# A change to a kernel

A Trainium2 kernel in raw Bass. Each change is traced through the code before it is run; then its result is given, and at the end why.

## The inputs

From the reference program:

~~~python
D_MODEL = 1024
BATCH = 1
SEQ = 512
DEPTH = 1
N_META = 16
BLOCK = 128
N_PAD = BLOCK - N_META
EPS = 1e-6
N_BRANCH = 4
SB_DIM = 64
SB_HEADS = D_MODEL // 128
SB_W = SB_HEADS * SB_DIM
RET_QK = 64
RET_V = 128
RET_HEADS = D_MODEL // 256
RET_QK_W = RET_HEADS * RET_QK
RET_V_W = RET_HEADS * RET_V
RW_DIM = 64
RW_HEADS = D_MODEL // 128
RW_W = RW_HEADS * RW_DIM
RW_W_LORA = 64
RW_A_LORA = 64
RW_V_LORA = 32
RW_G_LORA = 128
RW_IN = 3 * RW_W + RW_W_LORA + RW_A_LORA + RW_G_LORA
RW_LN_EPS = 64e-5
SW_DIM = 64
SW_QH = D_MODEL // 128
SW_KVH = SW_QH // 4
SW_G = SW_QH // SW_KVH
SW_Q_W = SW_QH * SW_DIM
SW_KV_W = SW_KVH * SW_DIM
WINDOW = 128
D_FF = 4 * D_MODEL
IN_SIZES = (SB_W, SB_W, SB_W,
            RET_QK_W, RET_QK_W, RET_V_W, RET_V_W,
            RW_IN,
            SW_Q_W, SW_KV_W, SW_KV_W,
            N_BRANCH * D_MODEL)
N_IN = 3 * SB_W + 2 * RET_QK_W + 2 * RET_V_W + RW_IN + SW_Q_W + 2 * SW_KV_W + N_BRANCH * D_MODEL
def setup_inputs(seed: int = 0) -> dict:
    key = jax.random.key(seed)
    keys = list(jax.random.split(key, 40))
    f32 = jnp.float32
    D = D_MODEL
    def nrm(shape, scale):
        return jax.random.normal(keys.pop(), shape, f32) * scale
    def gain(shape):
        return 1.0 + nrm(shape, 0.05)
    return {
        'x': nrm((BATCH, SEQ, D), 1.0),
        'meta': nrm((N_META, D), 1.0),
        'norm1_g': gain((DEPTH, D)),
        'w_in': nrm((DEPTH, D, N_IN), D ** -0.5),
        'rw_mu': jax.random.uniform(keys.pop(), (DEPTH, RW_IN), f32),
        'rw_w0': jax.random.uniform(keys.pop(), (DEPTH, RW_W), f32, -6.0, -1.0),
        'rw_w2': nrm((DEPTH, RW_W_LORA, RW_W), 0.5 * RW_W_LORA ** -0.5),
        'rw_a0': nrm((DEPTH, RW_W), 0.5),
        'rw_a2': nrm((DEPTH, RW_A_LORA, RW_W), 0.5 * RW_A_LORA ** -0.5),
        'rw_g2': nrm((DEPTH, RW_G_LORA, RW_W), RW_G_LORA ** -0.5),
        'rw_kk': 1.0 + nrm((DEPTH, RW_W), 0.1),
        'rw_ka': 1.0 + nrm((DEPTH, RW_W), 0.1),
        'rw_rk': nrm((DEPTH, RW_HEADS, RW_DIM), 0.1),
        'rw_ln_g': gain((DEPTH, RW_W)),
        'rw_ln_b': nrm((DEPTH, RW_W), 0.02),
        'rw_v0': nrm((DEPTH - 1, RW_W), 0.5),
        'rw_v1': nrm((DEPTH - 1, D, RW_V_LORA), D ** -0.5),
        'rw_v2': nrm((DEPTH - 1, RW_V_LORA, RW_W), 0.5 * RW_V_LORA ** -0.5),
        'sw_qn_g': gain((DEPTH, SW_DIM)),
        'sw_kn_g': gain((DEPTH, SW_DIM)),
        'sw_sink': nrm((DEPTH, SW_QH), 0.5),
        'p_sb': nrm((DEPTH, SB_W, D), SB_W ** -0.5),
        'p_ret': nrm((DEPTH, RET_V_W, D), RET_V_W ** -0.5),
        'p_rw': nrm((DEPTH, RW_W, D), RW_W ** -0.5),
        'p_sw': nrm((DEPTH, SW_Q_W, D), SW_Q_W ** -0.5),
        'w_o': nrm((DEPTH, D, D), D ** -0.5),
        'norm2_g': gain((DEPTH, D)),
        'w_up': nrm((DEPTH, D, D_FF), D ** -0.5),
        'w_down': nrm((DEPTH, D_FF, D), 0.5 * D_FF ** -0.5),
    }
def setup_inputs(seed=0):
    import zlib
    import numpy as np
    out = dict(_drawn_inputs(seed))
    spreads = {}
    factors = {'rw_w2': 8.0,
     'rw_kk': 2.827,
     'rw_ln_g': 4.39,
     'rw_ln_b': 8.0,
     'sw_qn_g': 8.0,
     'sw_kn_g': 8.0,
     'sw_sink': 8.0,
     'norm2_g': 2.855}
    for name, (base, spread) in spreads.items():
        noise = np.random.default_rng([zlib.crc32(name.encode()), seed]).standard_normal(out[name].shape)
        drawn = base * np.exp(spread * noise) if base else spread * noise
        out[name] = __import__('jax').numpy.asarray(drawn.astype(out[name].dtype))
    for name, factor in factors.items():
        out[name] = (out[name] * factor).astype(out[name].dtype)
    return out
~~~

## The kernel

This version passes the check below. Parts that the changes do not touch are left out, as marked.

~~~python
from contextlib import ExitStack
import numpy as np
import concourse.bass as bass
from concourse import mybir
ALU = mybir.AluOpType
ACT = mybir.ActivationFunctionType
AX = mybir.AxisListType
F32 = mybir.dt.float32
F32R = mybir.dt.float32r
P = 128
D = 1024
KD = D // P
T = 512
NB = T // P
N_META = 16
MB = 32
L = MB + T
# ... lines 18 to 21 left out
HD = 64
SBH = 8
# ... lines 24 to 38 left out
SB_E = 3
# ... lines 40 to 154 left out
CONST_AT, _o = {}, 0
for _k, _v in CONSTS.items():
    CONST_AT[_k] = (_o, _v.shape[1])
# ... lines 158 to 166 left out
SBUF_BASE, SBUF_END, LINE = 16512, 229248, 128
def build(nc, x, meta, weights, lora, consts, params, gain, out):
    with ExitStack() as ctx:
        cursor = [SBUF_BASE]
        def place(name, shape, dt=F32, at=None):
            size = 4 * int(np.prod(shape[1:]))
            size = (size + LINE - 1) // LINE * LINE
            if at is None:
                at = cursor
            t = nc.alloc_sbuf_tensor_at(name, shape, dt, offset=at[0])
            at[0] += size
            assert at[0] <= SBUF_END, (name, at[0])
            return t
# ... lines 180 to 196 left out
        at = [region]
# ... lines 198 to 204 left out
        at = [region]
        sb_q = place("sb_q", [P, 4, T], at=at)
        sb_k = place("sb_k", [P, 4, L], at=at)
# ... lines 208 to 213 left out
        SG = place("rw_sig_g", [P, L], at=at)
# ... lines 215 to 218 left out
        WA = place("rw_wa", [P, L], at=at)
# ... lines 220 to 222 left out
        at = [mix_at]
# ... lines 224 to 235 left out
        at = [max(at[0], prep_end)]
        stage = place("stage", [P, 2, L], at=at)
        at = [mix_at]
        post = {k: place("rwp_" + k, [P, T], at=at) for k in ("sq", "rs", "bon")}
        top = SBUF_END - 4 * (2 * T + KD * T + KD * T + 2 * 4 * T)
        at = [top + 4 * 2 * T]
        gate_t = place("gate_t", [P, KD, T], at=at)
        merged = place("merged", [P, KD, T], at=at)
# ... lines 244 to 250 stand in the diff
        sb_vm = place("sb_vm", [MB, T], at=at)
        sb_kmd = place("sb_kmd", [P, 4, P], at=at)
        sb_vmd = place("sb_vmd", [P, SBH, HD], at=at)
        sb_e0 = place("sb_e0", [P, SB_N], at=at)
        sb_s_lo = place("sb_s_lo", [P, SB_N], F32R, at=[at[0]])
        sb_s = place("sb_s", [P, SB_N], at=at)
        sb_cs_lo = place("sb_cs_lo", [P, SBW[1] + SBW[2]], F32R, at=[at[0]])
        sb_cs = place("sb_cs", [P, SBW[1] + SBW[2]], at=at)
        sb_cs_hi = place("sb_cs_hi", [P, SBW[1] + SBW[2]], F32R, at=at)
# ... lines 260 to 265 stand in the diff
        assert at[0] >= sb_end_at, (at[0], sb_end_at)
        ret_in_at = at[0]
        sb_e1_at = [ret_in_at]
        sb_e = [sb_e0] + [place(f"sb_e{i}", [P, SB_N], at=sb_e1_at) for i in range(1, SB_E)]
        assert sb_e1_at[0] <= top
# ... lines 271 to 273 left out
        assert at[0] <= top
        at = [region]
        rg = place("ret_g", [P, 4, T], at=at)
        ro_at = at[0]
        ro = place("ret_o", [P, RETH, T], at=at)
        rth = place("ret_th", [P, 4, T], at=[ro_at])
# ... lines 280 to 286 left out
        at = [region]
# ... lines 288 to 294 left out
        at = [max(at[0], ret_end)]
        dq = place("sw_q", [P, 4, T], at=at)
        dk = place("sw_k", [P, L], at=at)
        dv = place("sw_v", [P, NB, P], at=at)
        assert at[0] <= ret_in_at
        dk2 = place("sw_k2", [P, 2, L], at=[ret_in_at])
        table_at = SBUF_BASE + 4 * CONST_AT["rw_mask"][0]
        assert [k for k in CONSTS][3:6] == ["rw_mask", "levels", "scan_keep"] and \
            CONST_AT["suffix"][0] - CONST_AT["rw_mask"][0] >= 2 * L
        dsq = place("sw_sq", [P, 2, L], at=[table_at])
        assert at[0] <= top
        at = [region]
# ... lines 307 to 313 left out
        pst = ctx.enter_context(nc.psum_tensor("pst", [P, 8, 512], F32))
        def scratch(name, shape):
            return nc.dram_tensor("wait_" + name, shape, F32).ap()
        spill = {"rgate": scratch("gate", (P, KD, T)), "bq": scratch("ret_q", (P, 2, T)),
                 "bk": scratch("ret_k", (P, 2, L)), "bv": scratch("ret_v", (P, NB, T)),
                 "bvm": scratch("ret_vm", (MB, T)), "bg": scratch("ret_g", (P, 4, T)),
                 "dq": scratch("sw_q", (P, 4, T)), "dk": scratch("sw_k", (P, L)),
                 "dv": scratch("sw_v", (P, NB, P)), "dvm": scratch("sw_vm", (MB, P))}
# ... lines 322 to 327 stand in the diff
        hi_ready = sem("hi_ready")
        lo_ready = sem("lo_ready")
# ... lines 330 to 335 left out
        hhi_ready = sem("hhi_ready")
        hlo_ready = sem("hlo_ready")
# ... lines 338 to 344 stand in the diff
        lg_ready, e_ready, rw_elem = sem("lg_ready"), sem("e_ready"), sem("rw_elem")
        tok_done, tok_act, tok_dve = sem("tok_done"), sem("tok_act"), sem("tok_dve")
# ... lines 347 to 365 left out
        ret_g_in, ret_v_in = sem("ret_g_in"), sem("ret_v_in")
        out_done = sem("out_done")
# ... lines 368 to 374 stand in the diff
            sem("z_done"), sem("z_ln"), sem("z_sp"), sem("z_spm"), sem("z_arg"),
# ... lines 376 to 388 stand in the diff
        ysw_ready = sem("ysw_ready")
# ... lines 390 to 394 left out
        def C(name, lo=0, hi=None, rows=P):
            a, n = CONST_AT[name]
# ... lines 397 to 407 left out
        def halves(row):
            return row.rearrange("p (a b) -> p a b", a=2)
# ... lines 410 to 412 left out
        def h_parts(b):
            if b == NB:
                return [(pst[:, 1, 0:KD * MB].rearrange("p (k c) -> p k c", k=KD), (slice(0, KD), slice(0, MB)), 3)]
            cols, n = slice(MB + P * b, MB + P * b + P), [1, 4, 6, 8][b]
            return [(pst[:, h_bank(b, i), :].rearrange("p (k c) -> p k c", k=4), (slice(4 * i, 4 * i + 4), cols), n + i)
# ... lines 418 to 422 left out
        def emptied(n):
# ... lines 424 to 428 left out
            if kind == "down":
                half, (c, kk) = a, b
# ... lines 431 to 437 stand in the diff
            return [(slice(CH * i, CH * i + CH), MB + P * (b - 1) + CH * i, CH) for i in range(2)]
# ... lines 439 to 445 left out
        def all_out(kind, job):
            return emptied(JOB_NO[job])
# ... lines 448 to 582 left out
        def _(pool):
# ... lines 584 to 597 left out
            def sb_values():
                pool.wait_ge(pool_step, 1)
                pool.wait_ge(*emptied(JOB_NO[("av", 1, 0)]))
                for h in range(SBH):
                    q = MB * (h % 4)
                    pool.dma_start(sb_vmd[q:q + MB, h, :], sb_vm[:, HD * h:HD * h + HD]).then_inc(sb_vmd_ready, 16)
# ... lines 604 to 606 left out
            def sb_mask(h):
                pool.wait_ge(z_sp, 2 * h + 1)
                keep_later(sb_s[:, 0:P].unsqueeze(1), 1).then_inc(z_spm, 1)
                pool.wait_ge(z_sp, 2 * h + 2)
                keep_later(sb_s[:, T:T + P].unsqueeze(1), 1)
                keep_later(diag23(sb_s), 2).then_inc(z_spm, 1)
            def sb_amask(h):
                e = sb_e[h % SB_E]
                pool.wait_ge(z_a, 2 * h + 2)
# ... lines 616 to 671 left out
        def _(act):
            steps = [0]
            def link(ins):
                ins.then_inc(act_step, 1)
                steps[0] += 1
                act.wait_ge(act_step, steps[0])
# ... lines 678 to 692 left out
            def token_scale(b):
# ... lines 694 to 697 left out
                A(rs0[0:r, b:b + 1], rs0[0:r, b:b + 1], ACT.Exp, scale=-0.5).then_inc(rs_ready, 1)
# ... lines 699 to 716 left out
            act.wait_ge(par_ready, 4)
            def c_copy(i):
# ... lines 719 to 722 left out
                A(halves(cbuf[:, i % 3, 1:L + 1]), pair(job_slot(n)), ACT.Copy).then_inc(c_copied, 1)
                after_job(n)
            def rw_prep(t):
# ... lines 726 to 739 left out
                A(tt["E1"][:], tt["LG"][:], ACT.Exp).then_inc(e_ready, 1)
                A(tt["E2"][:], tt["LGX"][:], ACT.Exp).then_inc(e_ready, 1)
                A(tt["E3"][:], tt["LG"][:], ACT.Exp, scale=-1.0).then_inc(e_ready, 1)
# ... lines 743 to 746 left out
                A(tt["RN"][:], tt["RN"][:], ACT.Exp, scale=-0.5, bias=float(10 * np.log(2.0))).then_inc(rn_ready, 1)
# ... lines 748 to 759 left out
            def spill_job(n):
# ... lines 761 to 765 left out
                func, scale, rows, to = ACT.Copy, 1.0, P, spill[kind]
# ... lines 767 to 770 left out
                else:
                    n_ = T
                    if kind == "rgate":
                        func, scale, dst = ACT.Tanh, 0.5, to[:, b, :]
                    elif kind in ("bv", "dv"):
                        n_ = 2 * P if kind == "bv" else P
                        cols = slice(n_ * a, n_ * a + n_)
                        if b:
                            dst = to[:, b - 1, cols]
                        else:
                            rows, dst = MB, spill[kind + "m"][:, cols]
                    else:
                        dst = to[:, a, :]
                    src, buf_in = one[0:rows, 0:n_], buf[0:rows, 0:n_]
                A(buf_in, src, func, scale=scale).then_inc(spill_copied, 1)
# ... lines 786 to 788 left out
            def reload_early():
                act.wait_ge(yl_ready, 4)
# ... lines 791 to 796 stand in the diff
                act.dma_start(rq[:], spill["bq"]).then_inc(ret_qk_in, 16)
                act.dma_start(rvm[:], spill["bvm"]).then_inc(ret_qk_in, 16)
                act.dma_start(rg[:], spill["bg"]).then_inc(ret_g_in, 16)
                act.dma_start(rv[:], spill["bv"]).then_inc(ret_v_in, 16)
                for tile, name in ((dq, "dq"), (dk, "dk"), (dv, "dv")):
                    act.dma_start(tile[:], spill[name]).then_inc(sw_in, 16)
            def job(n):
# ... lines 804 to 806 left out
                if kind in ("aq", "ak", "gate", "up") + SPILLED:
# ... lines 808 to 811 left out
                if kind == "aq":
                    A(sb_q[:, a, :], one, ACT.Copy, scale=float(HD) ** -0.5).then_inc(job_out[kind], 1)
                elif kind == "ak":
                    A(halves(sb_k[:, a, :]), two, ACT.Copy).then_inc(job_out[kind], 1)
                elif kind == "gate":
# ... lines 817 to 819 left out
                    if b % 4 == 3:
                        use_tables("exp_and_others")
                        act.wait_ge(job_out[kind], i + 1)
                        A(gate_t[:, b - 3:b + 1], gate_t[:, b - 3:b + 1], ACT.Tanh, scale=0.5).then_inc(gate_tanh, 1)
# ... lines 824 to 835 left out
            def sb_meta(grp):
                act.wait_ge(zm_done, grp + 1)
                link(A(sb_em[:], pst[:, 7, :], ACT.Abs))
# ... lines 839 to 851 stand in the diff
                e0, e1 = sb_pieces(sb_e[h % SB_E])
                act.wait_ge(z_done, 2 * h + 1)
# ... lines 854 to 863 stand in the diff
                act.wait_ge(z_spm, 2 * h + 2)
                A(sb_s_hi[1][:], sb_s[:, T:SB_N], ACT.Copy).then_inc(s_hi, 1)
                act.wait_ge(cs_ready, h + 1)
                A(sb_cs_hi[:], sb_cs[:], ACT.Copy).then_inc(cs_split, 1)
            def sb_arg(h):
                e0, e1 = sb_pieces(sb_e[h % SB_E])
# ... lines 870 to 876 stand in the diff
            def sb_end(grp):
                for t in (2 * grp, 2 * grp + 1):
                    act.wait_ge(o_done, t + 1)
                    if t == 0:
                        assert PIECES[piece[0]][0] >= y_free(BRANCH_SB)
                        act.wait_ge(dense_done, y_free(BRANCH_SB))
                    A(y_hi[:, t, :], pst[:, 1 + 2 * (t % 2), :], ACT.Copy).then_inc(yh_ready, 1)
# ... lines 884 to 890 stand in the diff
                    act.wait_ge(ro_done, b)
                    A(ro[:, :, P * (b - 1):P * b], pst[:, 7 if b % 2 else 1, :].rearrange("p (h i) -> p h i", h=RETH),
# ... lines 893 to 898 left out
            def ret_norm(h):
                act.wait_ge(rss_done, h + 1)
                link(A(rsq[:, h % 2, :], pst[:, 4 + h % 2, :], ACT.Ln, scale=-1.0 / P, bias=EPS))
                A(rsq[:, h % 2, :], rsq[:, h % 2, :], ACT.Exp, scale=-0.5).then_inc(rrs_ready, 1)
                act.wait_ge(ry_ready, h + 1)
                if h == 0:
                    assert PIECES[piece[0]][0] >= y_free(BRANCH_RET)
                    act.wait_ge(dense_done, y_free(BRANCH_RET))
                A(y_hi[:, h, :], ro[:, h, :], ACT.Copy).then_inc(yh_ready, 1)
            def sw_square(i):
# ... lines 909 to 911 left out
                if i >= 2:
                    act.wait_ge(dn_ready, i - 1)
                A(dsq[:, i % 2, 0:n], src, ACT.Square).then_inc(dsq_ready, 1)
            def sw_norm(i):
                sq = dsq[:, i % 2, 0:T if i else L]
                act.wait_ge(dss_done, i + 1)
# ... lines 918 to 922 left out
                A(sq, sq, ACT.Exp, scale=-0.5).then_inc(drs_ready, 1)
            def sw_keys():
                act.wait_ge(dn_ready, 1)
                act.wait_ge(ro_done, NB)
                for kv in range(2):
                    own, other = slice(HD * kv, HD * kv + HD), slice(HD - HD * kv, P - HD * kv)
                    act.dma_start(dk2[other, kv, :], dk[own, :]).then_inc(dk2_in, 16)
# ... lines 930 to 933 left out
            def sw_probs(i):
                st = dst_[:, i % 2]
                act.wait_ge(dmx_ready, i + 1)
                A(st[:, 2, :], st[:, 2, :], ACT.Exp).then_inc(dexp_ready, 1)
# ... lines 938 to 944 left out
            def sw_out(i):
                b, kv = i // 2, i % 2
                act.wait_ge(do_done, i + 1)
                o = pst[:, 6, P:3 * P].rearrange("p (t q) -> p t q", t=2)
                if i < YSW_STEPS:
                    A(ysw[:, 2 * kv:2 * kv + 2, P * b:P * b + P], o, ACT.Copy).then_inc(ysw_ready, 1)
# ... lines 951 to 954 left out
                A(y_hi[:, 2 * kv:2 * kv + 2, P * b:P * b + P], o, ACT.Copy).then_inc(yh_ready, 1)
# ... lines 956 to 963 left out
            def merge_tile(k):
# ... lines 965 to 967 left out
                A(x_hi[:, k, :], merged[:, k, :], ACT.Copy, scale=0.5).then_inc(m_hi, 1)
            def norm2(b):
                if b == 0:
                    act.wait_ge(m_lo, KD)
                act.wait_ge(*all_out("wo", ("wo", 3, b)))
                link(A(h2n[:, b, :], x2[:, b, :], ACT.Square, accum_out=ss2[:, 0, b:b + 1]))
                link(A(ss2[:, 1, b:b + 1], ss2[:, 0, b:b + 1], ACT.Ln, scale=1.0 / D, bias=EPS))
                A(ss2[:, 1, b:b + 1], ss2[:, 1, b:b + 1], ACT.Exp, scale=-0.5).then_inc(rs2_ready, 1)
            def norm2_turn(b):
                for k in range(KD):
                    if k % 4 == 0:
                        act.wait_ge(h2t_done, 2 * b + k // 4 + 1)
                    A(x_hi[:, k, P * b:P * b + P], norm2_psum(b, k), ACT.Copy, scale=PAR("norm2_g", k))\
                        .then_inc(h2hi_ready, 1)
# ... lines 982 to 990 stand in the diff
            nc.scalar.preload_act_table_set("exp_and_others")
            pieces(RW_PREP_FILL[1])
            for b, (n, c0) in enumerate(rw_blocks):
# ... lines 994 to 1000 left out
                for l in range(levels_of[b]):
                    for g in range(2 if l else 0):
                        act.wait_ge(c1_done[g], level0[b] - b + l)
                        for to, at_, hs, bank in by_parity(b, g):
                            last = A(C1[to, hs, 0:m], two(pst[at_, bank, 0:128])[:, :, 0:m], ACT.Copy)
# ... lines 1006 to 1032 left out
            for t in range(4):
                act.wait_ge(postv_done, t + 1)
                link(A(post["rs"][:], pst[:, 7 - 4 * (t % 2), :], ACT.Ln, scale=1.0 / HD, bias=RW_LN_EPS))
                A(post["rs"][:], post["rs"][:], ACT.Exp, scale=-0.5).then_inc(postr_ready, 1)
# ... lines 1037 to 1047 left out
        def _(dve):
            steps = [0]
            def link(ins):
                ins.then_inc(dve_step, 1)
                steps[0] += 1
                dve.wait_ge(dve_step, steps[0])
# ... lines 1054 to 1077 left out
            V.tensor_scalar(half_wa[:], par[:, a:a + 8], 0.5, None, ALU.mult).then_inc(par_ready, 1)
            a, _ = PARAM_AT["rw_ka"]
            V.tensor_scalar(one_minus_ka[:], par[:, a:a + 4], -1.0, 1.0, ALU.mult, ALU.add).then_inc(par_ready, 1)
            V.tensor_scalar(gain_q[:], PAR("qn", 0), float(HD) ** -0.5, None, ALU.mult).then_inc(par_ready, 1)
            V.memset(cbuf[:, :, 0:1], 0.0).then_inc(par_ready, 1)
            def c_mix(i, dst):
                dve.wait_ge(c_copied, i + 1)
                cur = cbuf[:, i % 3, 1:L + 1]
                link(V.tensor_tensor(cdif[:], cbuf[:, i % 3, 0:L], cur, ALU.subtract))
                V.scalar_tensor_tensor(out=dst, in0=cdif[:], scalar=PAR("rw_mu", PHASE_C[i][1]), in1=cur,
                                       op0=ALU.mult, op1=ALU.add).then_inc(c_mixed, 1)
# ... lines 1089 to 1096 stand in the diff
                c_mix(2 + 3 * t, kt)
                V.tensor_scalar(KKR, kt, PAR("rw_kk", t), None, ALU.mult).then_inc(kkr_ready, 1)
# ... lines 1099 to 1103 left out
                link(V.tensor_scalar(LAM, LAM, 1.0, -0.5 * float(np.exp(-0.5)), ALU.add, ALU.mult))
                link(V.tensor_tensor_scan(LG, C("scan_keep"), LAM, 0.0, ALU.mult, ALU.add))
                V.tensor_tensor(LGX, LG, LAM, ALU.subtract).then_inc(lg_ready, 1)
                dve.wait_ge(lora_act, 2 * t + 2)
                link(V.tensor_scalar(AA, AA, 1.0, 0.5, ALU.add, ALU.mult))
                link(V.tensor_scalar(T1, AA, PAR("rw_ka", t), one_minus_ka[:, t:t + 1], ALU.mult, ALU.add))
                link(V.tensor_tensor(kt, kt, T1, ALU.mult))
# ... lines 1111 to 1113 left out
                V.tensor_scalar(halves(RN), pst[:, 4:6, 0:HL], 1e-24, None, ALU.max).then_inc(kkclamped, 1)
# ... lines 1115 to 1134 left out
            def job(n):
# ... lines 1136 to 1147 left out
                elif kind == "proj":
# ... lines 1149 to 1152 left out
                    if a == br_order[0]:
                        V.scalar_tensor_tensor(out=merged[:, b, :], in0=gate_t[:, b, :], scalar=1.0, in1=one,
                                               op0=ALU.add, op1=ALU.mult).then_inc(job_out[kind], 1)
                    else:
                        link(V.scalar_tensor_tensor(out=one, in0=gate_t[:, b, :], scalar=1.0, in1=one,
                                                    op0=ALU.add, op1=ALU.mult))
                        V.tensor_tensor(merged[:, b, :], one, merged[:, b, :], ALU.add).then_inc(job_out[kind], 1)
                elif kind == "wo":
                    dve.wait_ge(x2_in, 16)
                    dst = x2[:, b, 2 * P * a:2 * P * a + 2 * P]
                    V.tensor_tensor(dst, pst[:, 2 * s, 0:2 * P], dst, ALU.add).then_inc(job_out[kind], 1)
                elif kind == "up":
# ... lines 1165 to 1167 left out
                    link(V.tensor_tensor(q, r, r, ALU.mult))
                    dve.wait_ge(u_hi_ready, i + 1)
                    V.tensor_tensor(u_lo[:, b, :], q, u_hi[:, b, :].bitcast(F32), ALU.subtract).then_inc(u_lo_ready, 1)
                elif kind == "down":
                    c, kk = b
                    if kk == FH // 2 - 1:
                        dve.wait_ge(dense_done, n + 1)
                        for blk in range(NB):
                            dst = x2[:, blk, T * c:T * c + T]
                            V.tensor_tensor(dst, pst[:, down_bank(c, blk), :], dst, ALU.add)\
                                .then_inc(job_out["down"], 1)
            def sb_keys():
                dve.wait_ge(zeros_ready, 3)
                dve.wait_ge(*all_out("ak", ("ak", 3, 0)))
# ... lines 1182 to 1188 stand in the diff
                                       op1=ALU.add).then_inc(zm_sp, 1)
            def sb_soft(h):
                e = sb_e[h % SB_E]
                dve.wait_ge(z_ln, 2 * h + 1)
# ... lines 1193 to 1205 stand in the diff
                link(V.tensor_tensor(cs2[:, P:], s2[:, P:], s3, ALU.add))
                V.tensor_tensor(cs1[:, P:], s1[:, P:], cs2, ALU.add).then_inc(cs_ready, 1)
                dve.wait_ge(cs_ready, h + 1)
                dve.wait_ge(s_hi, 2 * h + 3)
                V.tensor_tensor(sb_s_lo[:, T:SB_N], sb_s[:, T:SB_N], sb_s_hi[1][:].bitcast(F32), ALU.subtract)\
# ... lines 1211 to 1218 left out
            def ret_gate():
                dve.wait_ge(ret_qk_in, 48)
                for t in range(2):
                    V.tensor_tensor(rqd[:, t, :].rearrange("p (b i) -> p b i", b=NB),
# ... lines 1223 to 1229 stand in the diff
                dve.wait_ge(rkt_done, b + 1)
                V.tensor_tensor(rkd[0:n], pst[0:n, 4, 0:2 * P].rearrange("p (h d) -> p h d", h=RETH),
# ... lines 1232 to 1239 left out
            def ret_out(b):
                if b < NB:
# ... lines 1242 to 1246 left out
                    for h in range(RETH):
                        r = slice(HD * (h % 2), HD * (h % 2) + HD)
                        V.scalar_tensor_tensor(out=rsz[r, h, :], in0=rsz[r, h, :], scalar=RET_CHUNK_DECAY[h],
                                               in1=pst[r, 4, 2 * P + P * (h // 2):3 * P + P * (h // 2)],
                                               op0=ALU.mult, op1=ALU.add).then_inc(rstate, 1)
                    dve.wait_ge(rstate, 4 * b + 4)
            def ret_norm(h):
                y = ro[:, h, :]
                dve.wait_ge(rrs_ready, h + 1)
                link(V.tensor_tensor(y, y, rsq[:, h % 2, :], ALU.mult))
                V.scalar_tensor_tensor(out=y, in0=y, scalar=0.5, in1=rg[:, h, :], op0=ALU.mult, op1=ALU.mult)\
# ... lines 1258 to 1260 left out
            def sw_norm(i):
                dve.wait_ge(drs_ready, i + 1)
                y = dq[:, i - 1, :] if i else dk[:]
                V.scalar_tensor_tensor(out=y, in0=y, scalar=gain_q[:] if i else PAR("kn", 0),
                                       in1=dsq[:, i % 2, 0:T if i else L], op0=ALU.mult, op1=ALU.mult)\
                    .then_inc(dn_ready, 1)
            def sw_keys():
                dve.wait_ge(dn_ready, 1)
# ... lines 1269 to 1275 stand in the diff
                st, sc = dst_[:, i % 2], dsc[:, i % 2]
                if i >= 2:
                    dve.wait_ge(dpt_done, i - 1)
                dve.wait_ge(ds_done, i + 1)
                for j in range(4):
                    slope = 2.0 ** (-8.0 * (4 * kv + j + 1) / SWH)
                    V.scalar_tensor_tensor(out=sc[:, j, MB:w], in0=C("sw_bias", MB if b else MB + P, MB + 2 * P),
                                           scalar=slope, in1=pst[:, 4 + j % 2, 2 * P * (j // 2):2 * P * (j // 2) + w - MB],
                                           op0=ALU.mult, op1=ALU.add)
                for par_ in range(2):
                    last = V.tensor_tensor(sc[:, par_:4:2, 0:MB],
                                           pst[:, 6 + par_, 0:2 * MB].rearrange("p (h m) -> p h m", h=2),
                                           C("sw_bias", 0, MB).unsqueeze(1).broadcast_to([P, 2, MB]), ALU.add)
                last.then_inc(ds_read, 1)
                dve.wait_ge(ds_read, i + 1)
                sink = par[:, PARAM_AT["sink"][0] + 4 * kv:PARAM_AT["sink"][0] + 4 * kv + 4]
                link(V.tensor_reduce(st[:, 0, :], sc[:, :, 0:w], AX.X, ALU.max))
                link(V.tensor_tensor(st[:, 0, :], st[:, 0, :], sink, ALU.max))
                link(V.tensor_scalar(st[:, 0, :], st[:, 0, :], -1.0, None, ALU.mult))
                V.tensor_tensor(st[:, 2, :], st[:, 0, :], sink, ALU.add).then_inc(dmx_ready, 1)
# ... lines 1296 to 1310 left out
            def sw_out(i):
                b, kv = i // 2, i % 2
# ... lines 1313 to 1338 left out
            for b, (n, c0) in enumerate(rw_blocks):
# ... lines 1340 to 1383 left out
                for g in range(2):
                    ts = slice(2 * g, 2 * g + 2)
                    for ci, (_, col, _) in enumerate(chunks_of(b)):
                        c = 2 * b - 1 + ci if b else 0
                        bank = 4 + 2 * g + ci
# ... lines 1389 to 1402 left out
                for ci in range(2):
# ... lines 1404 to 1411 left out
                    V.tensor_tensor(nxt, nxt, NG[:, ci], ALU.add).then_inc(q_ready, 1)
                    dve.wait_ge(q_ready, c + 1)
            def post_center(t):
                dve.wait_ge(post_done, 3 * t + 1)
                V.scalar_tensor_tensor(out=KR[:, t, 0, MB:L], in0=pst[:, 4 - 3 * (t % 2), :], scalar=-1.0 / HD,
                                       in1=KR[:, t, 0, MB:L], op0=ALU.mult, op1=ALU.add).then_inc(postc_ready, 1)
# ... lines 1418 to 1441 left out
        def _(pe):
# ... lines 1443 to 1500 left out
            feature_job(PHASE_C[0], ALL, 1, 2)
# ... lines 1502 to 1508 stand in the diff
                    pe.wait_ge(lora_act, 2 * t)
                for i in range(2):
                    last = M(pst[:, 4 + i, 0:HL], w2[:, P * t:P * t + P], WA[0:HD, HL * i:HL * i + HL],
                             start=True, stop=True)
                last.then_inc(lora_done, 1)
                for i in range(2):
                    last = M(pst[:, 6 + i, 0:HL], a2[:, P * t:P * t + P], WA[HD:P, HL * i:HL * i + HL],
# ... lines 1516 to 1538 left out
            def job(n, part, parts):
# ... lines 1540 to 1590 left out
                elif kind == "down":
# ... lines 1592 to 1597 left out
                    for j in range(2):
                        f = 2 * kk + j
                        ws = slice(T * j, T * j + T)
                        for blk in range(NB):
# ... lines 1602 to 1604 left out
                            toks = slice(P * blk, P * blk + P)
# ... lines 1606 to 1608 left out
                    last.then_inc(dense_done, 1)
            def sb_rows(h):
# ... lines 1611 to 1631 stand in the diff
                grp, j = h // 4, h % 4
                o = 2 * P + 3 * MB - MB * j
                suffix, ones, meta_rows = sb_mask_r[:, 0:P], sb_mask_r[:, P:2 * P], sb_mask_r[:, o:o + P]
                def add(kb, first, mask, values):
                    bank, c = SB_AT[kb]
                    return M(pst[:, bank, c + first:c + SBW[kb]], mask, values, start=False, stop=True,
                             skip_group_check=True)
                def add_meta(first, values):
                    return M(pst[:, 7, first:T], meta_rows, values, start=False, stop=True, skip_group_check=True)
                def add_own(part, half):
                    def s(kb):
                        c = SB_COL[kb] - (0 if part else T * half)
                        return (sb_s_lo if part else sb_s_hi[half])[:, c:c + SBW[kb]]
                    if half == 0:
                        add(0, 0, suffix, s(0))
# ... lines 1647 to 1666 left out
                add(0, P, ones, sb_cs_lo[:, 0:SBW[1]]).then_inc(z_arg, 1)
                add(1, P, ones, sb_cs_lo[:, SBW[1]:]).then_inc(z_arg, 1)
# ... lines 1669 to 1672 left out
            def sb_o(h):
# ... lines 1674 to 1679 left out
                if h == 1:
                    pe.wait_ge(*all_out("av", ("av", 1, NB)))
                bank = 1 + 2 * (t % 2)
# ... lines 1683 to 1688 left out
            def sb_end(grp):
                pe.wait_ge(sb_vmd_ready, 16 * SBH)
# ... lines 1691 to 1714 left out
            def ret_out(b):
# ... lines 1716 to 1725 left out
                if b:
                    pe.wait_ge(rsc_ready, 2 * b)
                    if b == 1:
                        pe.wait_ge(rqd_ready, 2)
# ... lines 1730 to 1739 left out
            def sw_sum(i):
                pe.wait_ge(dsq_ready, i + 1)
                if i:
                    pe.wait_ge(drs_ready, i)
# ... lines 1744 to 1748 left out
                last.then_inc(dss_done, 1)
            def sw_scores(i):
                b, kv = i // 2, i % 2
# ... lines 1752 to 1758 stand in the diff
                w = 2 * P if b else P
                for j in range(4):
                    h = 4 * kv + j
                    r = slice(HD * (h % 2), HD * (h % 2) + HD)
                    o = 2 * P * (j // 2)
                    M(pst[:, 4 + j % 2, o:o + w], dq[r, h // 2, P * b:P * b + P],
                      dk2[r, kv, MB + P * (b + 1) - w:MB + P * (b + 1)], start=True, stop=True)
                if i >= 2:
                    pe.wait_ge(ysw_ready, i - 1)
                for j in range(4):
                    h = 4 * kv + j
                    r = slice(HD * (h % 2), HD * (h % 2) + HD)
                    last = M(pst[:, 6 + j % 2, MB * (j // 2):MB * (j // 2) + MB], dq[r, h // 2, P * b:P * b + P],
                             dk2[r, kv, 0:MB], start=True, stop=True)
                last.then_inc(ds_done, 1)
            def sw_turn(i):
                b = i // 2
                pe.wait_ge(dp_ready, i + 1)
                own = MB + (P if b else 0)
# ... lines 1778 to 1788 left out
            def sw_out(i):
                b, kv = i // 2, i % 2
# ... lines 1791 to 1806 left out
                for t in range(2):
                    for par_ in range(2):
                        last = M(o[par_][:, t], dvmd[:, kv, 2 * t + par_, :], dpmt[:, i % 2, :], start=False, stop=True,
                                 skip_group_check=True)
# ... lines 1811 to 1832 left out
            for b, (n, c0) in enumerate(rw_blocks):
# ... lines 1834 to 1924 left out
                for ci, (_, col, _) in enumerate(chunks):
# ... lines 1926 to 1934 left out
                    if ci == 0:
                        for t in range(4):
                            for own in range(2):
                                for cj, (rows, _, _) in enumerate(chunks):
                                    for par_ in range(2):
                                        h = 2 * t + par_
                                        dst = pst[HD * par_:HD * par_ + HD, 6 + cj, CH * t:CH * t + CH]
                                        if own:
                                            last = M(dst, FK[rows, h, 1, :], AM[rows, h, 3, :], start=False, stop=True,
                                                     skip_group_check=True)
                                        else:
                                            M(dst, VT[rows, HD * h:HD * h + HD], AM[rows, h, 1, :], start=(t == 0),
                                              stop=True, skip_group_check=True)
                        last.then_inc(yi_done, 1)
                        pe.wait_ge(yi_done, b)
                    for t in range(4):
                        for par_ in range(2):
                            r = slice(HD * par_, HD * par_ + HD)
                            last = M(pst[r, 6 + ci, CH * t:CH * t + CH], QQ[r, c % 2, t, :], KR[r, t, 1, col:col + CH],
# ... lines 1954 to 1960 stand in the diff
            for t in range(4):
# ... lines 1962 to 1964 left out
                M(pst[:, 6, :], g2[:, P * t:P * t + P], SG[:, MB:L], start=True, stop=True).then_inc(post_done, 1)
# ... lines 1966 to 2002 left out
~~~

## The check

Each version is built for the chip and then run in the instruction-level simulator with its race detector on. The run must end, and the outputs must be finite and agree with the reference within bounds. A version can fail by a data race, a semaphore race, a deadlock, NaN or inf, wrong values, a read of memory that it has not written, or a refusal by the build. The simulator fills memory that was never written with NaN and refuses most reads of bytes that still belong to an earlier tile.

## Change 1, to the kernel above

~~~diff
--- before.py
+++ after.py
@@ -244,7 +244,7 @@
         y_hi = place("y_hi", [P, 4, T], F32R, at=at)
         y_lo = place("y_lo", [P, 4, T], F32R, at=at)
         SBW = [T, T - P, T - 2 * P, T - 3 * P]
-        SB_COL = [0, T, 2 * T - P, 3 * T - 3 * P]
+        SB_COL = [0, T, 2 * T, 2 * T - P]
         SB_N = sum(SBW)
         at = [sb_at]
         sb_v = place("sb_v", [P, NB, T], at=at)
@@ -260,6 +260,10 @@
         sb_em = place("sb_em", [P, T], at=at)
         sb_sm = place("sb_sm", [P, T], at=at)
         sb_end_at = at[0]
+        at = [SBUF_BASE + 4 * CONST_AT["rw_mask"][0]]
+        sb_qx = place("sb_qx", [P, 2, T - P], at=at)
+        sb_kx = [place("sb_kx0", [P, 2 * P], at=at), place("sb_kx1", [P, 2 * P], at=[top + 4 * (SB_N - T)])]
+        assert at[0] <= SBUF_BASE + 4 * CONST_AT["suffix"][0] and SB_N - T + 2 * P <= 2 * T
         sb_s_hi = [place("sb_s_hi0", [P, T], F32R, at=lor_at), place("sb_s_hi1", [P, SB_N - T], F32R, at=[top])]
         assert lor_at[0] <= lor_end and SB_N - T <= 2 * T
         at = [top - 4 * (2 * T + 2 * L + T)]
@@ -322,6 +326,7 @@
         def sem(name):
             return ctx.enter_context(nc.semaphore(name))
         const_in, table_in = sem("const_in"), sem("table_in")
+        swap_in = [sem(f"swap_in{i}") for i in range(2)]
         xb_in = [sem(f"xb_in{b}") for b in range(NB)]
         x_in = sem("x_in")
         raw_in = [sem(f"raw_in{i}") for i in range(RAW_SLOTS)]
@@ -338,7 +343,7 @@
         par_ready = sem("par_ready")
         zeros_ready = sem("zeros_ready")
         c_copied, c_mixed = sem("c_copied"), sem("c_mixed")
-        mix_tanh, sg_ready = sem("mix_tanh"), sem("sg_ready")
+        tanh_done = sem("tanh_done")
         lora_done, lora_act = sem("lora_done"), sem("lora_act")
         kkr_ready, kksq_ready, kksum_done, kkclamped, rn_ready = (
             sem("kkr_ready"), sem("kksq_ready"), sem("kksum_done"), sem("kkclamped"), sem("rn_ready"))
@@ -368,7 +373,7 @@
         job_out = {k: sem(k + "_out") for k in
                    ("aq", "ak", "av", "gate", "proj", "wo", "up", "down")}
         gate_tanh = sem("gate_tanh")
-        sb_kmd_ready, sb_vmd_ready = sem("sb_kmd_ready"), sem("sb_vmd_ready")
+        keys_copied, sb_vmd_ready = sem("keys_copied"), sem("sb_vmd_ready")
         zm_done, zm_ln, zm_sp, zm_arg, zm_a = (
             sem("zm_done"), sem("zm_ln"), sem("zm_sp"), sem("zm_arg"), sem("zm_a"))
         z_done, z_ln, z_sp, z_spm, z_arg, z_a, z_am, o_done = (
@@ -376,13 +381,13 @@
             sem("z_a"), sem("z_am"), sem("o_done"))
         sb_used = sem("sb_used")
         s_hi, s_lo, cs_ready, cs_split = sem("s_hi"), sem("s_lo"), sem("cs_ready"), sem("cs_split")
-        rg_tanh, rqd_ready = sem("rg_tanh"), sem("rqd_ready")
+        rqd_ready = sem("rqd_ready")
         rkt_done, rkd_ready, rs_done, rsc_ready, rkv_done, rstate, ro_done, ro_ready = (
             sem("rkt_done"), sem("rkd_ready"), sem("rs_done"), sem("rsc_ready"), sem("rkv_done"), sem("rstate"),
             sem("ro_done"), sem("ro_ready"))
         rsq_ready, rss_done, rrs_ready, ry_ready = sem("rsq_ready"), sem("rss_done"), sem("rrs_ready"), sem("ry_ready")
-        dsq_ready, dss_done, drs_ready, dn_ready, dk2_own, dk2_in = (
-            sem("dsq_ready"), sem("dss_done"), sem("drs_ready"), sem("dn_ready"), sem("dk2_own"), sem("dk2_in"))
+        dsq_ready, dss_done, drs_ready, dn_ready, dk2_in = (
+            sem("dsq_ready"), sem("dss_done"), sem("drs_ready"), sem("dn_ready"), sem("dk2_in"))
         ds_done, ds_read, dmx_ready, dexp_ready, dp_ready, dpt_done, dpt_act, dpt_dve, do_done = (
             sem("ds_done"), sem("ds_read"), sem("dmx_ready"), sem("dexp_ready"), sem("dp_ready"), sem("dpt_done"),
             sem("dpt_act"), sem("dpt_dve"), sem("do_done"))
@@ -431,7 +436,8 @@
                 return job_out["down"], 4 * (2 * half + c) + 4
             return job_out[kind], kind_no(n) + 1
         def diag23(tile):
-            return tile[:, SB_COL[2] - P:SB_N].rearrange("p (a b) -> p a b", a=2)[:, :, P:2 * P]
+            return tile[:, SB_COL[3]:SB_COL[3] + 2 * P].rearrange("p (a b) -> p a b", a=2)
+        sb_rest = pst[:, 5:7, :].rearrange("p a b -> p (a b)")[:, 0:SB_N - T]
         def chunks_of(b):
             if b == 0:
                 return [(slice(0, MB), 0, MB)]
@@ -791,6 +797,9 @@
                 for i in range(2):
                     act.wait_ge(spill_out[i], 16 * (len(SPILL_NO) // 2))
                 act.dma_start(gate_t[:], spill["rgate"]).then_inc(gates_in, 16)
+                act.wait_ge(*all_out("aq", ("aq", 3, 0)))
+                swap_halves(0)
+                swap_halves(1)
             def reload_late():
                 act.wait_ge(yl_ready, 8)
                 act.dma_start(rk[:], spill["bk"]).then_inc(ret_qk_in, 16)
@@ -839,13 +848,17 @@
                 link(A(sb_em[:], sb_em[:], ACT.Exp, scale=-1.0))
                 A(sb_em[:], sb_em[:], ACT.Ln, bias=1.0).then_inc(zm_ln, 1)
             def sb_pieces(tile):
-                return tile[:, 0:T], tile[:, T:SB_N].rearrange("p (a b) -> p a b", a=2)
+                return tile[:, 0:T], tile[:, T:SB_N]
             def sb_prep():
                 high(UNIT_NO[units_of(("av", 1, 0))[-1]] + 1)
                 act.wait_ge(yl_ready, 4)
                 A(sb_mask_r[:, 0:P], C("suffix"), ACT.Copy)
                 A(sb_mask_r[:, P:2 * P], C("neg_ones"), ACT.Copy)
                 A(sb_mask_r[:, 2 * P:], C("carry_meta"), ACT.Copy).then_inc(s_hi, 1)
+            def swap_halves(t):
+                for to, at_ in ((slice(0, HD), slice(HD, P)), (slice(HD, P), slice(0, HD))):
+                    act.dma_start(sb_kx[t % 2][to, :], sb_k[at_, t, MB + P:MB + 3 * P]).then_inc(swap_in[t % 2], 16)
+                    act.dma_start(sb_qx[to, t % 2, :], sb_q[at_, t, P:T]).then_inc(swap_in[t % 2], 16)
             def sb_z(h):
                 if h >= SB_E:
                     act.wait_ge(sb_used, (h - SB_E) // 2 + 1)
@@ -854,10 +867,12 @@
                 link(A(e0, pst[:, 4, :], ACT.Abs))
                 A(e0, e0, ACT.Exp, scale=-1.0)
                 act.wait_ge(z_done, 2 * h + 2)
-                link(A(e1, pst[:, 5:7, 0:3 * P], ACT.Abs))
+                link(A(e1, sb_rest, ACT.Abs))
                 A(e0, e0, ACT.Ln, bias=1.0).then_inc(z_ln, 1)
                 link(A(e1, e1, ACT.Exp, scale=-1.0))
                 A(e1, e1, ACT.Ln, bias=1.0).then_inc(z_ln, 1)
+                if h in (1, 3):
+                    swap_halves((h + 3) // 2)
             def sb_sums(h):
                 act.wait_ge(z_spm, 2 * h + 1)
                 A(sb_s_hi[0][:], sb_s[:, 0:T], ACT.Copy).then_inc(s_hi, 1)
@@ -870,7 +885,7 @@
                 act.wait_ge(z_arg, 2 * h + 1)
                 A(e0, pst[:, 4, :], ACT.Exp).then_inc(z_a, 1)
                 act.wait_ge(z_arg, 2 * h + 2)
-                A(e1, pst[:, 5:7, 0:3 * P], ACT.Exp).then_inc(z_a, 1)
+                A(e1, sb_rest, ACT.Exp).then_inc(z_a, 1)
                 if h % 4 == 3:
                     act.wait_ge(zm_arg, h // 4 + 1)
                     A(sb_em[:], pst[:, 7, :], ACT.Exp).then_inc(zm_a, 1)
@@ -884,7 +899,7 @@
             def ret_gate():
                 use_tables("exp_and_others")
                 act.wait_ge(ret_g_in, 16)
-                A(rth[:], rg[:], ACT.Tanh, scale=0.5).then_inc(rg_tanh, 1)
+                A(rth[:], rg[:], ACT.Tanh, scale=0.5).then_inc(tanh_done, 1)
                 use_tables("natural_log_exp_and_others")
             def ret_out(b):
                 if b:
@@ -982,9 +997,9 @@
             c_copy(0)
             c_copy(1)
             act.wait_ge(c_mixed, 1)
-            A(WA[0:HD, :], WA[0:HD, :], ACT.Tanh).then_inc(mix_tanh, 1)
+            A(WA[0:HD, :], WA[0:HD, :], ACT.Tanh).then_inc(tanh_done, 1)
             act.wait_ge(c_mixed, 2)
-            A(SG[:], SG[:], ACT.Tanh, scale=0.5).then_inc(mix_tanh, 1)
+            A(SG[:], SG[:], ACT.Tanh, scale=0.5).then_inc(tanh_done, 1)
             act.wait_ge(par_ready, 3)
             for t in range(4):
                 rw_prep(t)
@@ -1089,8 +1104,8 @@
                 dve.wait_ge(c_mixed, i + 1)
             c_mix(0, WA[:])
             c_mix(1, SG[:])
-            dve.wait_ge(mix_tanh, 2)
-            V.tensor_scalar(SG[:], SG[:], 1.0, 0.5, ALU.add, ALU.mult).then_inc(sg_ready, 1)
+            dve.wait_ge(tanh_done, 2)
+            V.tensor_scalar(SG[:], SG[:], 1.0, 0.5, ALU.add, ALU.mult).then_inc(par_ready, 1)
             for t in range(4):
                 LAM, AA, LG, LGX, KKR, T1, SQ, RN, BB, E1, E2, E3 = (tt[k][:] for k in tmp_names)
                 kt, rt = KH[:, t, :], KR[:, t, 1, :]
@@ -1182,7 +1197,7 @@
                 for h in range(SBH):
                     r = slice(HD * (h % 2), HD * (h % 2) + HD)
                     V.tensor_copy(sb_kmd[r, h // 2, MB * (h % 4):MB * (h % 4) + MB], sb_k[r, h // 2, 0:MB])\
-                        .then_inc(sb_kmd_ready, 1)
+                        .then_inc(keys_copied, 1)
             def sb_meta(grp):
                 dve.wait_ge(zm_ln, grp + 1)
                 V.scalar_tensor_tensor(out=sb_sm[:], in0=pst[:, 7, :], scalar=0.0, in1=sb_em[:], op0=ALU.max,
@@ -1193,13 +1208,13 @@
                 V.scalar_tensor_tensor(out=sb_s[:, 0:T], in0=pst[:, 4, :], scalar=0.0, in1=e[:, 0:T],
                                        op0=ALU.max, op1=ALU.add).then_inc(z_sp, 1)
                 dve.wait_ge(z_ln, 2 * h + 2)
-                V.scalar_tensor_tensor(out=halves(sb_s[:, T:SB_N]), in0=pst[:, 5:7, 0:3 * P], scalar=0.0,
-                                       in1=halves(e[:, T:SB_N]), op0=ALU.max, op1=ALU.add).then_inc(z_sp, 1)
+                V.scalar_tensor_tensor(out=sb_s[:, T:SB_N], in0=sb_rest, scalar=0.0, in1=e[:, T:SB_N],
+                                       op0=ALU.max, op1=ALU.add).then_inc(z_sp, 1)
             def sb_sums(h):
                 dve.wait_ge(s_hi, 2 * h + 2)
                 V.tensor_tensor(sb_s_lo[:, 0:T], sb_s[:, 0:T], sb_s_hi[0][:].bitcast(F32), ALU.subtract).then_inc(s_lo, 1)
                 dve.wait_ge(z_spm, 2 * h + 2)
-                s1, s2, s3 = sb_s[:, SB_COL[1]:SB_COL[2]], sb_s[:, SB_COL[2]:SB_COL[3]], sb_s[:, SB_COL[3]:SB_N]
+                s1, s2, s3 = (sb_s[:, SB_COL[kb]:SB_COL[kb] + SBW[kb]] for kb in (1, 2, 3))
                 cs1, cs2 = sb_cs[:, 0:SBW[1]], sb_cs[:, SBW[1]:SBW[1] + SBW[2]]
                 V.tensor_copy(cs2[:, 0:P], s2[:, 0:P])
                 V.tensor_copy(cs1[:, 0:P], s1[:, 0:P])
@@ -1223,7 +1238,7 @@
                                     rq[:, t, :].rearrange("p (b i) -> p b i", b=NB),
                                     C("ret_qdec", P * t, P * t + P).unsqueeze(1).broadcast_to([P, NB, P]),
                                     ALU.mult).then_inc(rqd_ready, 1)
-                dve.wait_ge(rg_tanh, 1)
+                dve.wait_ge(tanh_done, 3)
                 V.scalar_tensor_tensor(out=rg[:], in0=rth[:], scalar=1.0, in1=rg[:], op0=ALU.add, op1=ALU.mult)
             def ret_scores(b):
                 n = P if b else MB
@@ -1269,7 +1284,7 @@
                 dve.wait_ge(ro_done, NB)
                 for kv in range(2):
                     own = slice(HD * kv, HD * kv + HD)
-                    V.tensor_copy(dk2[own, kv, :], dk[own, :]).then_inc(dk2_own, 1)
+                    V.tensor_copy(dk2[own, kv, :], dk[own, :]).then_inc(keys_copied, 1)
             def sw_scores(i):
                 b, kv = i // 2, i % 2
                 w = MB + (2 * P if b else P)
@@ -1502,7 +1517,7 @@
             feature_job(PHASE_C[1], ALL, 1, 2)
             def lora(t):
                 if t == 0:
-                    pe.wait_ge(mix_tanh, 1)
+                    pe.wait_ge(tanh_done, 1)
                     pe.wait_ge(table_in, 32)
                 else:
                     pe.wait_ge(kkclamped, t)
@@ -1611,21 +1626,29 @@
                 return slice(HD * (h % 2), HD * (h % 2) + HD)
             def sb_meta(grp):
                 if grp == 0:
-                    pe.wait_ge(sb_kmd_ready, SBH)
+                    pe.wait_ge(keys_copied, SBH)
                 else:
                     pe.wait_ge(zm_a, grp)
                 for t in (2 * grp, 2 * grp + 1):
                     last = M(pst[:, 7, :], sb_kmd[:, t, :], sb_q[:, t, :], start=(t == 2 * grp), stop=(t == 2 * grp + 1))
                 last.then_inc(zm_done, 1)
-            SB_AT = [(4, 0), (5, 0), (6, 0), (6, 2 * P)]
+            SB_AT = [(4, 0), (5, 0), (6, 0), (5, 3 * P)]
             def sb_z(h):
                 r = sb_rows(h)
+                t, other = h // 2, sb_rows(h + 1)
+                if h:
+                    pe.wait_ge(swap_in[t % 2], 16 * 4 * (t // 2 + 1))
                 for kb in range(NB):
                     if h and kb < 2:
                         pe.wait_ge(z_a, 2 * h - 1 + kb)
                     bank, c = SB_AT[kb]
-                    last = M(pst[:, bank, c:c + T - P * kb], sb_k[r, h // 2, MB + P * kb:MB + P * kb + P],
-                             sb_q[r, h // 2, P * kb:T], start=(kb < 3), stop=True, skip_group_check=(kb == 3))
+                    if h and kb in (1, 2):
+                        keys = sb_kx[t % 2][other, P * (kb - 1):P * kb]
+                        queries = sb_qx[other, t % 2, P * (kb - 1):T - P]
+                    else:
+                        keys, queries = sb_k[r, t, MB + P * kb:MB + P * kb + P], sb_q[r, t, P * kb:T]
+                    last = M(pst[:, bank, c:c + T - P * kb], keys, queries,
+                             start=(kb < 3), stop=True, skip_group_check=(kb == 3))
                     if kb in (0, NB - 1):
                         last.then_inc(z_done, 1)
             def sb_arg(h):
@@ -1752,7 +1775,7 @@
                 if i == 0:
                     pe.wait_ge(rrs_ready, RETH)
                     pe.wait_ge(dn_ready, 5)
-                    pe.wait_ge(dk2_own, 2)
+                    pe.wait_ge(keys_copied, SBH + 2)
                     pe.wait_ge(dk2_in, 32)
                 else:
                     pe.wait_ge(ds_read, i)
@@ -1954,7 +1977,7 @@
                                      start=False, stop=True, skip_group_check=True)
                     last.then_inc(yy_done, 1)
             pe.wait_ge(yy_copied, 2 * NB)
-            pe.wait_ge(sg_ready, 1)
+            pe.wait_ge(par_ready, 5)
             def post_sum(t):
                 M(pst[:, 4 - 3 * (t % 2), :], headsum, KR[:, t, 0, MB:L], start=True, stop=True).then_inc(post_done, 1)
             post_sum(0)
~~~

### Trace

1. The hunks, in order.
- `SB_COL` becomes [0, 512, 1024, 896], with `SBW` = [512, 384, 256, 128] and `SB_N` = 1280.
- New tiles: `sb_qx` [P,2,384] and `sb_kx0` [P,256] over the `rw_mask` constants; `sb_kx1` [P,256] at `top + 4*768`.
- New semaphores `swap_in0/1`. `mix_tanh` and `rg_tanh` merge into `tanh_done`, `sg_ready` into `par_ready`, `sb_kmd_ready` and `dk2_own` into `keys_copied`.
- `diag23` takes columns 896:1152; `sb_rest` is banks 5 and 6 flattened, 768 columns.
- `reload_early` issues `swap_halves(0)` and `(1)`; ACT `sb_z(1)` and `sb_z(3)` issue `swap_halves(2)` and `(3)`.
- ACT and DVE read `sb_rest`; `s1, s2, s3` are sliced by `SBW`.
- PE: block 3 moves from (6, 256) to (5, 384); blocks 1 and 2 of heads h ≥ 1 read swapped copies on the other 64 partitions.

2. Column layout. `sb_rest` column j matches `sb_s` column 512 + j. Block 1 is bank 5, 0:384, so 512:896. Block 3 is bank 5, 384:512, so 896:1024, equal to `SB_COL[3]`. Block 2 is bank 6, 0:256, so 1024:1280, equal to `SB_COL[2]`. `diag23` gives all of block 3 and the first 128 columns of block 2, the two diagonal squares. In `add_own`, half 1 subtracts 512 and gives 0, 512, 384, inside the 768 columns of `sb_s_hi[1]`. The indices agree, and every column read has a matmul writer.

3. Written bits. Block 1 has `start=True` on bank 5. The Trainium skill, "PSUM — Partial Sum Buffer", states that this clears the bits of the whole bank on the quadrants written, here all four, and that a later matmul without the flag overwrites where bits are clear. Block 3 (`start=False`, columns 384:512) therefore overwrites. The later `add` calls find set bits and accumulate.

4. Swap contents. For h = 1: t = 0, `r` = 64:128, `other = sb_rows(2)` = 0:64. `sb_kx[0][0:64]` holds `sb_k[64:128, 0, MB+P:MB+3P]`, head 1's key blocks 1 and 2. For kb = 2, `sb_qx[other, 0, 128:384]` is query columns 256:512, width 256 = `SBW[2]`. Both operands start on the same partition. The values are right.

5. `swap_in` counts. Each call makes 4 DMAs, 64 counts. Heads 1 to 3 need 64, heads 4 to 7 need `16*4*2` = 128. Can `swap_halves(2)` fill the count for the wait at 64? It is issued after `act.wait_ge(z_done, 4)`, which PE raises after passing that wait in `sb_z(1)`. For `swap_in1`, `swap_halves(3)` follows `z_done` ≥ 8, after the waits in h = 2 and 3. Both waits are met only by their own DMAs.

6. Overwrite of slot 0. `swap_halves(2)` rewrites `sb_kx0` and `sb_qx[:, 0]`, read by head 1. `z_done` ≥ 4 is raised by block 3 of head 1, and matmuls complete in program order, so the reads are over. Head 3 and `z_done` ≥ 8 close slot 1 likewise. No cycle forms: head 4 needs a DMA issued after head 1 only.

7. Swap sources. `reload_early` waits on `all_out("aq", ("aq", 3, 0))`, which covers `sb_q`. `sb_k` is written by the "ak" jobs on ACT under `job_out["ak"]`, and no printed line waits on that semaphore before the first two swaps. The job order, and any wait inside `job`, stand in lines left out, so this stays open.

8. Aliased bytes. `sb_qx` and `sb_kx0` need 768 + 256 = 1024 columns, below the 2L = 1088 asserted for that range. `sb_kx1` spans 768:1024 words above `top`, ending where `gate_t` begins at `top + 4*2*T`; it misses `sb_s_hi1`. `dsq` shares the `rw_mask` bytes; its `sw_square` lead-in is left out. The swaps follow `act.wait_ge(yl_ready, 4)`; whether that covers the last mask readers is not printed.

9. Merged semaphores. `tanh_done` is raised only by ACT: 1 (`WA`), 2 (`SG`), 3 (`rth`). `par_ready` has five DVE increments after the change; `act.wait_ge(par_ready, 4)` precedes `c_copy`, on which the fifth depends through `c_copied` and `tanh_done`, so 4 is unambiguous, and PE's wait at 5 needs all. `keys_copied` reaches 8 from `sb_keys`; the further two sit behind `ro_done` ≥ 4, raised by PE. The PE wait at 10 needs all ten.

10. Row tiles in PE `sb_z`. Each matmul contracts 64 partitions, so its row tile is 0:64 or 64:128. Before the change, blocks 2 and 3 shared bank 6 from the same rows `r`. After it, for h = 1:
- kb 0: rows 64:128, bank 4;
- kb 1: rows 0:64, bank 5, columns 0:384;
- kb 2: rows 0:64, bank 6, columns 0:256;
- kb 3: rows 64:128, bank 5, columns 384:512.
Blocks 1 and 3 now write bank 5, all 128 partitions, from different row tiles.

11. Does anything separate them? The waits `pe.wait_ge(z_a, 2*h - 1 + kb)` occur for kb < 2, ahead of block 1, and concern ACT. Block 1 increments nothing (`kb in (0, NB - 1)` only), and no wait stands before block 3. The Trainium skill, "TensorE: Matmul & The Clock Gate", states that matmuls of different row groups run concurrently, starting a few nanoseconds apart, in order of start and end. The PSUM page states that different row tiles must not use one bank at the same time, whatever the columns, and that software has to synchronise them.

12. Does block 2 in between close it? Block 2 uses the same rows as block 1, so it cannot stream until block 1 has streamed its 384 columns, and block 3 starts no earlier than block 2. On the array this leaves only block 1's drain, about 128 cycles, to overlap block 3's fill. That is a timing margin, not a completion signal: no semaphore ties block 3 to the end of block 1. The layout looks arranged for this margin, and the Trainium skill does not say whether an intervening matmul of the same row tile counts as synchronisation. For h = 0 all four blocks use `r`, so the pair first arises at h = 1 and repeats to h = 7.

13. Neighbours across heads. Head h's block 0 writes bank 4 after `z_a` ≥ 2h − 1, and block 1 writes bank 5 after `z_a` ≥ 2h, which ACT raises after reading `sb_rest` of head h − 1. Those are ordered.

14. Weighing. Layout, counts and slot reuse close. Two suspicions remain, both races: the bank 5 pair from different row tiles with no semaphore between them, present on every schedule from h = 1, and the earlier read of `sb_k` by `swap_halves(0)`, which depends on unprinted lines. The first rests on printed lines, though queue order through block 2 may be enough to clear it. The forecast is a data race, most likely the bank 5 conflict in `sb_z(1)`.

Verdict before the run: it fails with a data race (chance of passing: 45 in 100).

### Result

The version failed with a data race.

~~~text
PsumBankConflict: PSUM bank conflict (core 0): PE WRITE(pst) and the earlier PE WRITE(pst) both use PSUM bank 5, partitions 0-31, and nothing orders them: the earlier instruction is PE instruction #3861 and engine PE is only synchronized with PE instructions through #3857. PSUM collision: two Tensor Engine matmuls from different row tiles (stationary operands at SBUF partitions 0 and 64, tiling mode 64x128) write the same PSUM bank quadrant (partitions 0-127 and 0-127) without ordering. The PE array runs different row tiles of one tiling mode concurrently; on trn2 this is NRT error 1004 (PSUM_COLLISION) at 4 or more fp32 columns per matmul and silently wrong sums at 1-2 columns.
Prior Instruction I-8969 :  PE Matmult wait:S[z_a]>=2 out=[dt.float32@pst_set+2560:[[4096, 128], [1, 384]]] in=[dt.float32@sb_qx_126_set:[[768, 64], [1, 384]], dt.float32@sb_kx0_127_set:[[256, 64], [1, 128]]] start_tensor_calc=True stop_tensor_calc=True tile_size=(64, 128) tile_position=(0, 0) 
Current Instruction I-8971 :  PE Matmult out=[dt.float32@pst_set+2944:[[4096, 128], [1, 128]]] in=[dt.float32@sb_q_70_set+131456:[[2048, 64], [1, 128]], dt.float32@sb_k_71_set+139680:[[2176, 64], [1, 128]]] start_tensor_calc=False stop_tensor_calc=True tile_size=(64, 128) tile_position=(64, 0)  update:S[z_done]++1
~~~

## Trying a fix

Steps 10 to 12 found this. I-8969 is head 1's block 1 (`sb_qx`, `sb_kx0`, tile 0, 384 columns); I-8971 is block 3 (`sb_q`, `sb_k`, tile 64, 128 columns). Block 2 between them orders nothing; block 3 needs a wait for block 1's completion.

~~~diff
--- before.py
+++ after.py
@@ -328,4 +328,5 @@
         const_in, table_in = sem("const_in"), sem("table_in")
         swap_in = [sem(f"swap_in{i}") for i in range(2)]
+        z_block1 = sem("z_block1")
         xb_in = [sem(f"xb_in{b}") for b in range(NB)]
         x_in = sem("x_in")
@@ -1643,4 +1644,6 @@
                         pe.wait_ge(z_a, 2 * h - 1 + kb)
                     bank, c = SB_AT[kb]
+                    if kb == NB - 1:
+                        pe.wait_ge(z_block1, h + 1)
                     if h and kb in (1, 2):
                         keys = sb_kx[t % 2][other, P * (kb - 1):P * kb]
@@ -1652,4 +1655,6 @@
                     if kb in (0, NB - 1):
                         last.then_inc(z_done, 1)
+                    elif kb == 1:
+                        last.then_inc(z_block1, 1)
             def sb_arg(h):
                 grp, j = h // 4, h % 4
~~~

Block 1 raises `z_block1` once per head and block 3 waits for `h + 1`, so bank 5 is ordered in every head without a cycle. The change removed five semaphores and added four, so one more restores the old total. Bank 6 now holds block 2 alone. A hidden fault could remain in the later swaps or the aliased `rw_mask` bytes, but head 1 already read its swapped copies. Chance of passing: 85 in 100.

The patched version passed the check.

The run confirms that block 3's wait on `z_block1` orders the two row tiles, and it reported no second fault; the patched version was not run on a chip. This cures the fault and keeps the swapped copies and the packing of `sb_rest`. It gives up any overlap of blocks 1 and 3. Head 0 waits too, where both blocks use rows `r` and need no such order.

## Why change 1 failed

The rule is in the message and in the Trainium skill, "PSUM — Partial Sum Buffer": different row tiles may not write one bank × quadrant at once, and software must synchronise them. Program order does not. Before the change, blocks 2 and 3 shared bank 6, but both used rows `r`, one row tile.

A chip has the same rule: where two such matmuls overlap, page and message both give error 1004 at 4 or more fp32 columns. Whether block 2 keeps blocks 1 and 3 from overlapping on silicon was not tested.

The trace in hindsight. Steps 10 and 11 decided it and hold. Step 12 rested on a guess about how block 2 streams behind block 1. The result settles the doubt of step 14, "queue order through block 2 may be enough", for the checker: an intervening matmul is not ordering.

Steps 7 and 8 rested on left-out lines. The patched version still reads `sb_k` in `swap_halves` with no added wait and keeps the same aliased tiles, so left-out lines likely order those accesses; the simulator reported no race there.

To carry over. When a change moves matmul operands to other partitions or repacks outputs into PSUM banks, list bank and row tile for every matmul. Two writers of one bank × quadrant from different row tiles of one tiling mode need a wait for the first one's completion, or an explicit drain, between them, even with disjoint columns or another matmul in between. Otherwise give both the same row tile, or move one output to another bank or quadrant.
